# A change to a kernel

A Trainium2 kernel in Tile for eight cores. Each change is traced through the code before it is run; then its result is given, and at the end why.

## The inputs

From the reference program:

~~~python
D_MODEL = 1024
BATCH = 1
SEQ = 1024
DEPTH = 1
HEAD_DIM = 64
NSA_HEADS = 4
NSA_KV_HEADS = 1
NSA_GROUP = NSA_HEADS // NSA_KV_HEADS
CMP_BLOCK = 32
CMP_STRIDE = 16
SEL_BLOCK = 32
SEL_TOPK = 4
WINDOW = 512
FORCE_SCORE = 1.0e4
S5_WIDTH = 256
S5_GROUP = 16
S5_GROUPS = S5_WIDTH // S5_GROUP
S5_STATE = 64
SB_HEADS = 4
D_FF = 2048
CONV_WIDTH = 3
Q_BLOCK = 128
NORM_EPS = 1e-6
NEG_INF = -1e30
N_BRANCHES = 3
NSA_Q = NSA_HEADS * HEAD_DIM
NSA_KV = NSA_KV_HEADS * HEAD_DIM
SB_WIDTH = SB_HEADS * HEAD_DIM
OFF_NSA_Q = 0
OFF_CMP = OFF_NSA_Q + NSA_Q
OFF_SEL = OFF_CMP + 2 * NSA_KV
OFF_WIN = OFF_SEL + 2 * NSA_KV
OFF_NSA_G = OFF_WIN + 2 * NSA_KV
OFF_S5 = OFF_NSA_G + NSA_HEADS * 3
OFF_SB = OFF_S5 + S5_WIDTH
OFF_MG = OFF_SB + 3 * SB_WIDTH
IN_COLS = OFF_MG + N_BRANCHES * D_MODEL
kernel_name = 'hybrid_nsa_s5_stickbreak_convffn'
~~~

The reference program's inputs, by name, type and shape, before any split over the cores:

~~~text
x: bfloat16 [1, 1024, 1024]
norm_mix: bfloat16 [1, 1024]
w_in: bfloat16 [1, 1024, 4748]
nsa_q_gain: bfloat16 [1, 64]
nsa_k_gain: bfloat16 [1, 3, 64]
cmp_pe: bfloat16 [1, 32, 64]
cmp_wk: bfloat16 [1, 1, 32, 64, 64]
cmp_wv: bfloat16 [1, 1, 32, 64, 64]
s5_a_re: bfloat16 [1, 16, 64]
s5_a_im: bfloat16 [1, 16, 64]
s5_log_dt: bfloat16 [1, 16]
s5_b_re: bfloat16 [1, 16, 64, 16]
s5_b_im: bfloat16 [1, 16, 64, 16]
s5_c_re: bfloat16 [1, 16, 16, 64]
s5_c_im: bfloat16 [1, 16, 16, 64]
s5_d: bfloat16 [1, 16, 16]
s5_w_glu: bfloat16 [1, 256, 256]
w_br_nsa: bfloat16 [1, 256, 1024]
w_br_s5: bfloat16 [1, 256, 1024]
w_br_sb: bfloat16 [1, 256, 1024]
w_out: bfloat16 [1, 1024, 1024]
norm_ffn: bfloat16 [1, 1024]
w_up: bfloat16 [1, 1024, 4096]
conv_w: bfloat16 [1, 3, 4096]
conv_b: bfloat16 [1, 4096]
w_down: bfloat16 [1, 2048, 1024]
~~~

## The kernel

This version passes the check below. Parts that the changes do not touch are left out, as marked.

~~~python
import math
import numpy as np
import ml_dtypes
import concourse.bass as bass
import concourse.tile as tile
from concourse import mybir
from concourse.kernels.custom_comms.mesh import tile_mesh_allgather_device, tile_mesh_alltoall_device
F32 = mybir.dt.float32
BF = mybir.dt.bfloat16
AF = mybir.ActivationFunctionType
OP = mybir.AluOpType
AX = mybir.AxisListType
NEG = -1e30
GROUPS = [list(range(8))]
MAGIC = 12582912.0
EPS = 1e-6
SLOPES = [2.0 ** (-2.0 * (i + 1)) for i in range(4)]
PAY = 102
def input_shard_spec():
    g = (None, ("core_a", "core_b", "hbm"), None)
    g4 = (None, ("core_a", "core_b", "hbm"), None, None)
    return {
        "s5_a_re": g, "s5_a_im": g, "s5_log_dt": (None, ("core_a", "core_b", "hbm")),
        "s5_b_re": g4, "s5_b_im": g4, "s5_c_re": g4, "s5_c_im": g4, "s5_d": g,
    }
def _tables():
# ... lines 27 to 68 left out
    qw[2] = qw[3] = np.repeat(SLOPES, 128)
    ident = np.eye(128, dtype=np.float32)
    key = np.arange(128)
    mown_s = np.where((key[None, :] <= q[:, None]) & (key[None, :] // 32 == q[:, None] // 32), 0.0, NEG)
# ... lines 73 to 79 left out
        for p_ in range(128):
            rpl[p_, r, 32 * r + p_ % 32] = 1.0
    shift = np.zeros((128, 130), np.float32)
    shift[np.arange(128), np.arange(128) + 2] = 2.0
    cb = np.concatenate([ident, mown_s, mown_w, mw0, ones, bones, tri, -ones,
                         rpl.reshape(128, 512), shift], axis=1)
    cf = np.zeros((128, 128 + 2 + 262 + 5), np.float32)
    cf[:, 0:128] = ident
    cf[:64, 128] = 1.0
    cf[64:, 129] = 1.0
# ... lines 90 to 93 left out
def kernel(tc, ins, outs):
    nc = tc.nc
    V, S, G, T = nc.vector, nc.scalar, nc.gpsimd, nc.tensor
# ... lines 97 to 105 left out
    d_cf = nc.inline_tensor(cfc, name="cfc")
    from contextlib import ExitStack
    with ExitStack() as es:
        cp = es.enter_context(tc.tile_pool(name="const", bufs=1))
        wst = es.enter_context(tc.tile_pool(name="wst", bufs=5))
        pp = es.enter_context(tc.tile_pool(name="psum", bufs=7, space=bass.MemoryType.PSUM))
        pacc = es.enter_context(tc.tile_pool(name="pacc", bufs=1, space=bass.MemoryType.PSUM))
        def chunk(shape, name):
            return wst.tile(shape, BF, name=name, tag="w")
        def ps(shape, dt=F32, name="ps"):
            return pp.tile(shape, dt, name=name, tag="ps")
        cur = {}
        KEEP = {"cb", "ptf", "gT", "cwT", "hTw", "epst", "onef", "xo", "xh", "Gt", "send", "recv", "oaT"}
        def c1(shape, dt=F32, name=None, tag=None):
            return (cp if name in KEEP else cur["c"]).tile(shape, dt, name=name, **({"tag": tag} if tag else {}))
        def w1(shape, dt=F32, name=None, bufs=None):
            return cur["w"].tile(shape, dt, name=name, tag=name, **({"bufs": bufs} if bufs else {}))
        done = set()
        def need(*names):
            while not all(n in done for n in names):
                yield
        def weave(*gens):
            gens = list(gens)
            while gens:
                for g in list(gens):
                    try:
                        next(g)
                    except StopIteration:
                        gens.remove(g)
        pending, loaded = [], []
        def after(later, earlier, sync=False):
            tc.add_manual_dep(later.ins, earlier.ins.name, mybir.DependencyInfo(
                mybir.DependencyClass.Sync if sync else mybir.DependencyClass.NoSync, mybir.DependencyReason.DATA), reason="order")
        def act(out, in_, func, **kw):
            i = S.activation(out, in_, func, **kw)
            after(i, loaded[-1])
            pending.append(i)
        def table(set_name):
            ld = S.preload_act_table_set(set_name)
            for i in pending + loaded[-1:]:
                after(ld, i)
            pending.clear()
            loaded.append(ld)
        mix = ExitStack()
        cur["c"] = mix.enter_context(tc.tile_pool(name="mix", bufs=1))
        cur["w"] = mix.enter_context(tc.tile_pool(name="mixw", bufs=2))
# ... lines 152 to 154 left out
        cf = c1([128, cfc.shape[1]], F32, "cf")
        nrm = c1([16, 128], BF, "nrm")
        xn = chunk([128, 8, 1024], "xn")
        wraw = chunk([128, 8, 896], "wraw")
        wKC = c1([128, 8, 128], BF, "wKC", tag="t1")
        wK = c1([128, 8, 128], BF, "wK", tag="t2")
        wVU = c1([128, 8, 96], BF, "wVU")
        s5p = c1([128, 3], BF, "s5p")
        s5b = c1([128, 2, 16], BF, "s5b")
# ... lines 164 to 170 left out
        table("natural_log_exp_and_others")
        S.dma_start(out=nrm[0:8, :], in_=ins["norm_mix"][0].rearrange("(k p) -> k p", p=128))
        S.dma_start(out=nrm[8:16, :], in_=ins["norm_ffn"][0].rearrange("(k p) -> k p", p=128))
        S.dma_start(out=s5p[:, 0:1], in_=ins["s5_a_re"][0].rearrange("g p -> (g p)").unsqueeze(1))
        S.dma_start(out=s5p[:, 1:2], in_=ins["s5_a_im"][0].rearrange("g p -> (g p)").unsqueeze(1))
        for g in range(2):
            S.dma_start(out=s5p[64 * g:64 * g + 64, 2:3], in_=ins["s5_log_dt"][0:1, g:g + 1].to_broadcast([64, 1]))
        nc.sync.dma_start(out=cb[:, 0:128], in_=d_cb[:, 0:128])
        for tb in range(8):
            nc.sync.dma_start(out=xn[:, tb, :], in_=x[0, 128 * tb:128 * tb + 128, :])
            if tb == 1:
                nc.sync.dma_start(out=cf[:], in_=d_cf[:, :])
            if tb == 4:
                nc.sync.dma_start(out=wraw[:, :, 256:320], in_=wr[:, :, 256:320])
        nc.sync.dma_start(out=wraw[:, :, 0:256], in_=wr[:, :, 0:256])
        nc.sync.dma_start(out=wraw[:, :, 320:652], in_=wr[:, :, 320:652])
        nc.sync.dma_start(out=cb[:, 128:], in_=d_cb[:, 128:])
        ident = cb[:, 0:128]
        ident4 = ident.unsqueeze(1).to_broadcast([128, 4, 128])
        mown_s, mown_w, mw0 = cb[:, 128:256], cb[:, 256:384], cb[:, 384:512]
        ones, bones, tri, nones = cb[:, 512:640], cb[:, 640:768], cb[:, 768:896], cb[:, 896:1024]
        rpl = cb[:, 1024:1536].rearrange("p (r c) -> p r c", r=4)
        shift = cb[:, 1536:1666]
        identf = cf[:, 0:128]
        nc.sync.dma_start(out=wraw[:, :, 768:832], in_=wr[:, :, bass.ds(908 + hd, 64)])
        nc.sync.dma_start(out=wraw[:, :, 832:896], in_=wr[:, :, bass.ds(1164 + hd, 64)])
        nc.sync.dma_start(out=wraw[:, :, 704:768], in_=wr[:, :, bass.ds(1420 + hd, 64)])
        nc.sync.dma_start(out=wVU[:, :, 64:96], in_=wr[:, :, bass.ds(652 + 32 * pid, 32)])
        G.dma_start(out=s5b[:, 0, :], in_=ins["s5_b_re"][0].rearrange("g p c -> (g p) c"))
        G.dma_start(out=s5b[:, 1, :], in_=ins["s5_b_im"][0].rearrange("g p c -> (g p) c"))
        G.dma_start(out=s5cn[:, 0, :], in_=ins["s5_c_re"][0].rearrange("g c p -> (g c) p"))
        G.dma_start(out=s5cn[:, 1, :], in_=ins["s5_c_im"][0].rearrange("g c p -> (g c) p"))
        for t_ in range(4):
            G.dma_start(out=s5d[32 * t_:32 * t_ + 32, :], in_=ins["s5_d"][0].rearrange("g c -> (g c)").unsqueeze(1))
        G.dma_start(out=g3[:, 0, :], in_=ins["nsa_q_gain"][0:1, :].to_broadcast([128, 64]))
        G.dma_start(out=g3[:, 1:4, :].rearrange("p j d -> p (j d)"),
                    in_=ins["nsa_k_gain"][0].rearrange("j d -> (j d)").unsqueeze(0).to_broadcast([128, 192]))
# ... lines 208 to 238 left out
        VV = c1([128, 12, 2, 65], BF, "VV")
# ... lines 240 to 256 left out
        wglu = wbrg[:, 6:8].rearrange("p a (b e) -> p (a b) e", e=256)
        for t_ in range(4):
            nc.sync.dma_start(out=wglu[32 * t_:32 * t_ + 32], in_=ins["s5_w_glu"][0].rearrange("(r c) e -> c r e", c=32))
        for b, nme in enumerate(("w_br_nsa", "w_br_s5", "w_br_sb")):
            nc.sync.dma_start(out=wbr[:, b], in_=ins[nme][0].rearrange("(k p) c -> p k c", p=128))
        wup = []
        wupr = ins["w_up"][0].rearrange("(k p) (v c) -> p k v c", p=128, v=2)
        def rsq(out, in_, scale, p=128):
            act(out, in_, AF.Ln, bias=epst[0:p, :], scale=scale)
            act(out, out, AF.Exp, scale=-0.5)
        gT = c1([128, 16], F32, "gT")
        cwT = c1([128, 128], F32, "cwT")
        peT = c1([64, 32], BF, "peT")
        gq = c1([128, 3, 64], F32, "gq")
        peT3 = c1([128, 16], BF, "peT3")
        hT = c1([128, 8, 1024], BF, "hT", tag="hT")
        ss = c1([128, 8], F32, "ss")
        rs = c1([128, 8], F32, "rs")
        R = c1([128, 1024], F32, "R")
        U = c1([128, 256], BF, "U")
        shared = {}
        gb = gT[:, 0:8].unsqueeze(2)
        def transposes(hf):
            for k2 in range(4):
                p_ = ps([128, 2, 512], BF)
                for b in range(4):
                    for kk in range(2):
                        T.transpose(p_[:, kk, 128 * b:128 * b + 128], xn[:, 4 * hf + b, 128 * (2 * k2 + kk):128 * (2 * k2 + kk) + 128], ident)
                dst = hT[:, 2 * k2:2 * k2 + 2, 512 * hf:512 * hf + 512]
                if k2 % 2 == 0:
                    S.copy(dst, p_[:])
                else:
                    V.tensor_copy(dst, p_[:])
        def stats(tb, on_act):
            if on_act:
                jk = w1([128, 1024], BF, "sbe")
                S.activation(jk[:], xn[:, tb], AF.Square, accum_out=ss[:, tb:tb + 1])
            else:
                jk = w1([128, 1024], BF, "kct")
                V.scalar_tensor_tensor(jk[:], xn[:, tb], 1.0, xn[:, tb], OP.mult, OP.mult, accum_out=ss[:, tb:tb + 1])
        for tb in range(2):
            stats(tb, tb % 2 == 0)
        sf = c1([128, 3], F32, "sf")
        V.tensor_copy(sf[:], s5p[:])
        are, aim = sf[:, 0:1], sf[:, 1:2]
        act(sf[:, 2:3], sf[:, 2:3], AF.Exp)
        zz = c1([128, 2], F32, "zz")
        V.tensor_scalar(zz[:], sf[:, 0:2], sf[:, 2:3], None, OP.mult)
        turn = c1([128, 1], F32, "turn")
        tr = c1([128, 1], F32, "tr")
        V.tensor_scalar(turn[:], zz[:, 1:2], 1.0 / (2 * math.pi), None, OP.mult)
        V.tensor_scalar(tr[:], turn[:], MAGIC, MAGIC, OP.add, OP.subtract)
        V.tensor_tensor(turn[:], turn[:], tr[:], OP.subtract)
        ph = c1([128, 2, 262], F32, "ph")
        V.tensor_scalar(ph[:, 0], cf[:, 130:392], turn[:], None, OP.mult)
        V.tensor_scalar(ph[:, 1], ph[:, 0], 0.25, None, OP.add)
        for i in range(2):
            rr = w1([128, 262], F32, "f512", bufs=1)
            V.tensor_scalar(rr[:], ph[:, i], MAGIC, MAGIC, OP.add, OP.subtract)
            V.tensor_tensor(ph[:, i], ph[:, i], rr[:], OP.subtract)
        E = c1([128, 5], F32, "E")
        act(E[:], cf[:, 392:397], AF.Exp, scale=zz[:, 0:1])
        table("trig_and_small")
        act(ph[:], ph[:], AF.Sin, scale=6.283184)
        sinT, cosT = ph[:, 0], ph[:, 1]
        table("natural_log_exp_and_others")
        for tb in range(2, 4):
            stats(tb, tb % 2 == 0)
        transposes(0)
        p_ = ps([128, 16], BF)
        T.transpose(p_[:], nrm[:], ident[0:16, 0:16])
        V.tensor_copy(gT[:], p_[:])
        for k in range(8):
            gk = gT[:, k:k + 1]
            V.tensor_scalar(wKC[:, k, 0:64], wraw[:, k, 256:320], gk, None, OP.mult)
            V.scalar_tensor_tensor(wKC[:, k, 64:128], wraw[:, k, 256:320], gk, wKC[:, k, 0:64], OP.mult, OP.subtract)
        for tb in range(4, 8):
            stats(tb, tb != 5)
        transposes(1)
        G.tensor_tensor(wK[:].rearrange("p k (a d) -> p k a d", a=2),
                        wraw[:, :, 384:640].rearrange("p k (a b d) -> p k a b d", a=2, b=2)[:, :, :, 0],
                        gb.unsqueeze(3).to_broadcast([128, 8, 2, 64]), OP.mult)
        PR = c1([128, 5], F32, "PR")
        PI = c1([128, 5], F32, "PI")
        qv = c1([128, 6], F32, "qv")
        Bb = c1([128, 2, 16], F32, "Bb")
        Cc = c1([128, 2, 16], F32, "Cc")
        D = c1([128, 2, 5, 16], F32, "D")
        W = c1([128, 2, 4, 16], F32, "W")
        t5 = c1([128, 4, 5, 16], F32, "t5")
        CA = c1([128, 2, 8, 2, 16], BF, "CA")
        BP = c1([128, 2, 7, 2, 16], BF, "BP")
        WX = c1([128, 2, 4, 2, 16], BF, "WX")
# ... lines 350 to 352 left out
        cdup = c1([32, 2, 2, 64], BF, "cdup")
        def s5_small():
            G.tensor_copy(cdup[:], s5cn[:].unsqueeze(2).to_broadcast([32, 2, 2, 64]))
            G.tensor_tensor(PR[:], E[:], cosT[:, 257:262], OP.mult)
            G.tensor_tensor(PI[:], E[:], sinT[:, 257:262], OP.mult)
            yield
            V.tensor_scalar(qv[:, 0:1], PR[:, 1:2], -1.0, None, OP.add)
            V.tensor_tensor(qv[:, 1:2], are, are, OP.mult)
            V.scalar_tensor_tensor(qv[:, 1:2], aim, aim, qv[:, 1:2], OP.mult, OP.add)
            V.reciprocal(qv[:, 1:2], qv[:, 1:2])
            yield
            V.tensor_tensor(qv[:, 2:3], qv[:, 0:1], are, OP.mult)
            V.scalar_tensor_tensor(qv[:, 2:3], PI[:, 1:2], aim, qv[:, 2:3], OP.mult, OP.add)
            V.tensor_tensor(qv[:, 3:4], qv[:, 0:1], aim, OP.mult)
            V.scalar_tensor_tensor(qv[:, 3:4], PI[:, 1:2], are, qv[:, 3:4], OP.mult, OP.subtract)
            V.tensor_scalar(qv[:, 4:6], qv[:, 2:4], qv[:, 1:2], None, OP.mult)
            yield
            bt = c1([128, 2, 16], F32, "bt")
            V.tensor_scalar(bt[:], s5b[:], qv[:, 5:6], None, OP.mult)
            V.scalar_tensor_tensor(Bb[:, 0], s5b[:, 0], qv[:, 4:5], bt[:, 1], OP.mult, OP.subtract)
            V.scalar_tensor_tensor(Bb[:, 1], s5b[:, 1], qv[:, 4:5], bt[:, 0], OP.mult, OP.add)
            yield
            p_ = ps([128, 2, 32], BF)
            for i in range(2):
                T.transpose(p_[:, i], cdup[:, i].rearrange("p a d -> p (a d)"), ident[0:32, 0:32])
            for g in range(2):
                V.tensor_copy(Cc[64 * g:64 * g + 64], p_[64 * g:64 * g + 64, :, 16 * g:16 * g + 16])
            yield
            def products(vr, vi, n):
                sh = [128, n, 16]
                a = lambda v: v[:, 0:n].unsqueeze(2).to_broadcast(sh)
                b = lambda v: v.unsqueeze(1).to_broadcast(sh)
                for j, (u_, v_) in enumerate(((PR, vr), (PI, vi), (PR, vi), (PI, vr))):
                    G.tensor_tensor(t5[:, j, 0:n], a(u_), b(v_), OP.mult)
            products(Bb[:, 0], Bb[:, 1], 4)
            G.tensor_tensor(W[:, 0], t5[:, 0, 0:4], t5[:, 1, 0:4], OP.subtract)
            G.tensor_tensor(W[:, 1], t5[:, 2, 0:4], t5[:, 3, 0:4], OP.add)
            yield
            sh4 = [128, 2, 2, 16]
            gmb = gm.unsqueeze(1).unsqueeze(3).to_broadcast(sh4)
            for t_ in range(4):
                G.tensor_tensor(WX[:, :, t_], W[:, :, 3 - t_].unsqueeze(2).to_broadcast(sh4), gmb, OP.mult)
            G.tensor_tensor(BP[:, :, 3], Bb[:].unsqueeze(2).to_broadcast(sh4), gmb, OP.mult)
            yield
            products(Cc[:, 0], Cc[:, 1], 5)
            G.tensor_tensor(D[:, 0], t5[:, 0], t5[:, 1], OP.subtract)
            V.scalar_tensor_tensor(D[:, 1], t5[:, 2], -1.0, t5[:, 3], OP.mult, OP.subtract)
            sh5 = [128, 5, 2, 16]
            for i in range(2):
                G.tensor_tensor(CA[:, i, 3:8], D[:, i].unsqueeze(2).to_broadcast(sh5),
                                gm.unsqueeze(1).unsqueeze(3).to_broadcast(sh5), OP.mult)
            done.add("s5s")
        def s5_setup():
            yield from need("K", "s5s")
            W1 = c1([128, 2, 128], BF, "W1")
            p_ = ps([128, 2, 128], BF)
            for i in range(2):
                T.transpose(p_[:, i], WX[:, i].rearrange("p t g c -> p (t g c)"), ident)
            V.tensor_copy(W1[:], p_[:])
            yield
            CAf = CA[:].rearrange("p i t g c -> p i (t g c)")
            BPf = BP[:].rearrange("p i t g c -> p i (t g c)")
            p_ = ps([128, 128])
            for t_ in range(4):
                for i in range(2):
                    o = 32 * (3 - t_)
                    T.matmul(p_[:], BPf[:, i, o:o + 128], CAf[:, i, o:o + 128], start=t_ == 0 and i == 0, stop=t_ == 3 and i == 1)
            dv = c1([128, 1], F32, "dv")
            G.tensor_copy(dv[:], s5d[:])
            TP = c1([128, 128], BF, "TP")
            V.scalar_tensor_tensor(TP[:], identf, dv[:], p_[:], OP.mult, OP.add)
            shared.update(W1=W1, CAf=CAf, TP=TP)
            done.add("s5p")
        hTw = c1([128, 8, 130], BF, "hTw")
        ppe = c1([64, 2, 64], F32, "ppe")
        hlo = c1([128, 8, 128], BF, "hlo", tag="t4")
        KC2 = c1([128, 1024], BF, "KC2")
        VCU = c1([128, 1024], BF, "VCU")
        Vsb = c1([128, 8, 2, 64], BF, "Vsb")
        QT = c1([64, 512], BF, "QT")
        KT = c1([64, 1024], BF, "KT")
        gts = c1([128, 4, 3], F32, "gts")
        def pe_terms():
            p_ = ps([64, 32], BF)
            T.transpose(p_[:], pe2[:], ident[0:32, 0:32])
            V.tensor_copy(peT[:], p_[:])
            p_ = ps([128, 16], BF)
            T.transpose(p_[:], pe3[:], ident[0:16, 0:16])
            V.tensor_copy(peT3[:], p_[:])
            p_ = ps([64, 2, 64])
            for l in range(32):
                T.matmul(p_[0:63, 0], peT[:, l:l + 1].to_broadcast([64, 63]), wk2[0:64, l], start=l == 0, stop=l == 31)
            for a in range(16):
                T.matmul(p_[0:63, 1], peT3[:, a:a + 1].to_broadcast([128, 63]), wv2[:, a], start=a == 0, stop=a == 15)
            V.tensor_copy(ppe[0:63], p_[0:63])
            yield
        def window():
            yield from need("R")
            xTw = c1([128, 8, 130], BF, "xTw", tag="t3")
            Rw = c1([128, 130], F32, "Rw")
            V.tensor_copy(xTw[:, :, 2:130], hT[:, :, bass.ds(128 * pid, 128)])
            V.tensor_copy(xTw[:, :, 0:2], hT[:, :, bass.ds(xrow, 2)])
            V.tensor_copy(Rw[:, 2:130], R[:, bass.ds(128 * pid, 128)])
            V.tensor_copy(Rw[:, 0:2], R[:, bass.ds(xrow, 2)])
            yield
            for k in range(8):
                hf_ = w1([128, 130], F32, "hf_")
                V.scalar_tensor_tensor(hf_[:], xTw[:, k], gT[:, k:k + 1], Rw[:], OP.mult, OP.mult)
                S.copy(hTw[:, k], hf_[:])
                G.tensor_tensor(hlo[:, k], hf_[:, 2:130], hTw[:, k, 2:130], OP.subtract)
                yield
            done.add("win")
            G.tensor_tensor(wraw[:, :, 768:896], wraw[:, :, 768:896], gb.to_broadcast([128, 8, 128]), OP.mult)
            G.tensor_tensor(wVU[:, :, 64:96], wVU[:, :, 64:96], gb.to_broadcast([128, 8, 32]), OP.mult)
            G.tensor_tensor(wVU[:, :, 0:64], wraw[:, :, 320:384], gb.to_broadcast([128, 8, 64]), OP.mult)
            yield
            for a in (448, 576, 704):
                G.tensor_tensor(wraw[:, :, a:a + 64], wraw[:, :, a:a + 64], gb.to_broadcast([128, 8, 64]), OP.mult)
            done.add("fold")
        def proj():
            pkc = []
            for n in range(2):
                c_ = slice(512 * n, 512 * n + 512)
                p_ = ps([128, 512])
                for k in range(8):
                    T.matmul(p_[:], wKC[:, k], hT[:, k, c_], start=k == 0, stop=k == 7)
                pkc.append(p_)
            rsq(rs[:], ss[:], 1.0 / 1024)
            for n in range(2):
                c_ = slice(512 * n, 512 * n + 512)
                p_ = ps([128, 512])
                for b in range(4):
                    T.matmul(p_[:, 128 * b:128 * b + 128], rs[:, 4 * n + b:4 * n + b + 1].to_broadcast([128, 128]), identf, start=True, stop=True)
                if n:
                    V.tensor_copy(R[:, c_], p_[:])
                else:
                    S.copy(R[:, c_], p_[:])
            done.add("R")
            yield
            for n in range(2):
                c_ = slice(512 * n, 512 * n + 512)
                p_ = pkc[n]
                t_ = w1([128, 512], F32, "kct")
                V.tensor_tensor(t_[:], p_[:], R[:, c_], OP.mult)
                S.copy(KC2[0:64, c_], t_[0:64])
                d_ = w1([128, 512], F32, "kd", bufs=1)
                V.tensor_tensor(d_[64:128, :], t_[0:64], KC2[0:64, c_], OP.subtract)
                V.tensor_tensor(KC2[64:128, c_], d_[64:128, :], t_[64:128], OP.add)
                yield
            done.add("kc")
            yield from pe_terms()
            for n in range(2):
                c_ = slice(512 * n, 512 * n + 512)
                p_ = ps([128, 512])
                for k in range(8):
                    T.matmul(p_[:], wK[:, k], hT[:, k, c_], start=k == 0, stop=k == 7)
                kt_ = w1([128, 512], F32, "kct")
                V.tensor_tensor(kt_[:], p_[:], R[:, c_], OP.mult)
                sq = w1([128, 512], BF, "sq", bufs=1)
                S.activation(sq[:], kt_[:], AF.Square)
# ... lines 513 to 515 left out
                rk = w1([128, 512], F32, "kd", bufs=1)
                rsq(rk[:], p2[:], 1.0 / 64)
                yield
                V.tensor_tensor(Ksel[0:64, c_], kt_[0:64, :], rk[0:64, :], OP.mult)
                G.tensor_tensor(Kwin[64:128, 512 + 512 * n:1024 + 512 * n], kt_[64:128, :], rk[64:128, :], OP.mult)
                yield
            V.tensor_copy(KWl[64:128, :], Kwin[64:128, bass.ds(128 * pid, 640)])
            V.tensor_copy(Kown[0:64, :], Ksel[0:64, bass.ds(128 * pid, 128)])
            V.tensor_copy(Kown[96:128, :], Ksel[96:128, bass.ds(128 * pid, 128)])
            done.add("K")
            yield
            yield from need("win")
            pq = ps([128, 268])
            for k in range(8):
                T.matmul(pq[:, 0:256], hTw[:, k, 2:130], wraw[:, k, 0:256], start=k == 0, stop=False)
            for k in range(8):
                T.matmul(pq[:, 0:256], hlo[:, k], wraw[:, k, 0:256], start=False, stop=k == 7)
            for k in range(8):
                T.matmul(pq[:, 256:268], hTw[:, k, 2:130], wraw[:, k, 640:652], start=k == 0, stop=k == 7)
            shared["pq"] = pq
            done.add("q")
            yield
            yield from need("fold")
            QTf = c1([64, 512, 2], BF, "QTf", tag="t4")
            for n in range(2):
                c_ = slice(512 * n, 512 * n + 512)
                p_ = ps([128, 512])
                for k in range(8):
                    T.matmul(p_[:], wraw[:, k, 768:896], hT[:, k, c_], start=k == 0, stop=k == 7)
                V.scalar_tensor_tensor(QTf[:, 256 * n:256 * n + 256].rearrange("p a b -> p (a b)"), p_[0:64, :], 0.125, R[0:64, c_], OP.mult, OP.mult)
                V.tensor_tensor(KT[:, c_], p_[64:128, :], R[64:128, c_], OP.mult)
                yield
            G.tensor_copy(QT[:].unsqueeze(2), QTf[:, :, bass.ds(pid % 2, 1)])
            done.add("sb")
            yield
            for n in range(2):
                c_ = slice(512 * n, 512 * n + 512)
                p_ = ps([128, 512])
                for k in range(8):
                    T.matmul(p_[0:96, :], wVU[:, k], hT[:, k, c_], start=k == 0, stop=k == 7)
                V.tensor_tensor(VCU[0:64, c_], p_[0:64, :], R[0:64, c_], OP.mult)
                for t_ in range(4):
                    V.tensor_tensor(U[32 * t_:32 * t_ + 32, 128 * n:128 * n + 128],
                                    p_[64:96, :].rearrange("p (j t) -> p t j", t=4)[:, t_],
                                    R[64:96, c_].rearrange("p (j t) -> p t j", t=4)[:, t_], OP.mult)
                yield
            G.tensor_copy(VCU[64:128, 0:1023], VCU[0:64, 1:1024])
            done.add("U")
            for t2 in range(4):
                p_ = ps([128, 2, 192])
                for a in range(2):
                    tb = 2 * t2 + a
                    hb = hT[:, :, 128 * tb:128 * tb + 128]
                    for k in range(8):
                        T.matmul(p_[:, a], hb[:, k],
                                 wraw[:, k, 384:768].rearrange("p (v e d) -> p v e d", v=3, e=2)[:, :, 1], start=k == 0, stop=k == 7)
                for a in range(2):
                    tb = 2 * t2 + a
                    S.activation(VV[:, 4 + tb, :, 0:64], p_[:, a, 0:128].rearrange("p (b d) -> p b d", b=2), AF.Copy, scale=rs[:, tb:tb + 1])
                    V.tensor_scalar(Vsb[:, tb], p_[:, a, 128:192].unsqueeze(1).to_broadcast([128, 2, 64]), rs[:, tb:tb + 1], None, OP.mult)
                yield
            G.tensor_copy(VVl[:], VV[:, bass.ds(pid, 5)])
            shared["pta"] = c1([128, 16, 512], BF, "pta", tag="hT")
            done.add("V")
        oaT = c1([128, 2, 130], BF, "oaT")
        oacc = c1([128, 4, 64], F32, "oacc")
        send = c1([128, 8, PAY], BF, "send")
        recv = c1([128, 8, PAY], BF, "recv")
        G.memset(send[:], 0.0)
        def branch(Q, rowp, natural, own, ownmask, ttiles, vsrc, gi, nm):
            mx = c1([128, 4, 3], F32, "mx" + nm)
            ns = len(natural)
            for h in range(4):
                for i, (rhs, m) in enumerate(natural):
                    p_ = ps([128, 512])
                    if m is not None:
                        T.matmul(p_[:, 0:128], ident, m, start=True, stop=False, skip_group_check=True)
                    T.matmul(p_[:], Q[:, 128 * h:128 * h + 128], rhs, start=m is None, stop=True, skip_group_check=True)
                    V.tensor_reduce(mx[:, h, i:i + 1], p_[:], AX.X, OP.max)
                    yield
            p_ = ps([128, 4, 128])
            for h in range(4):
                T.matmul(p_[:, h], Q[:, 128 * h:128 * h + 128], own, start=True, stop=False)
                T.matmul(p_[:, h], ident, ownmask, start=False, stop=True)
            V.tensor_reduce(mx[:, :, ns:ns + 1].rearrange("p h o -> p (h o)"), p_[:], AX.X, OP.max)
            yield
            m4 = c1([128, 4], F32, "m4" + nm)
            V.tensor_reduce(m4[:], mx[:, :, 0:ns + 1], AX.X, OP.max, negate=True)
            dg = w1([128, 4, 128], BF, "dg", bufs=1)
            V.tensor_tensor(dg[:], ident.unsqueeze(1).to_broadcast([128, 4, 128]), m4[:].unsqueeze(2).to_broadcast([128, 4, 128]), OP.mult)
            yield
            p_ = ps([1, 512])
            T.matmul(p_[:], ones[:, 0:1], dg[:].rearrange("p h q -> p (h q)"), start=True, stop=True)
            V.tensor_copy(Q[rowp:rowp + 1, :], p_[:])
            yield
            yield from need("V")
            pts = []
            pta = shared["pta"][:, 0:5] if nm == "w" else shared["pta"][:, 5:14]
            for i, (lhs, m) in enumerate(ttiles):
                p_ = ps([128, 512])
                T.matmul(p_[:], lhs, Q[:], start=True, stop=m is None)
                if m is not None:
                    T.matmul(p_[:], m, ident4, start=False, stop=True)
                pt = pta[:, i]
# ... lines 620 to 633 left out
        def nsa_q():
            yield from need("q")
            pq = shared["pq"]
            qsq = w1([128, 256], F32, "t256", bufs=1)
            S.activation(qsq[:], pq[:, 0:256], AF.Square)
            qss = c1([128, 4], F32, "qss")
            V.tensor_reduce(qss[:], qsq[:].rearrange("p (h d) -> p h d", h=4), AX.X, OP.add)
            rsq(qss[:], qss[:], 1.0 / 64)
            yield
            qn = c1([128, 4, 64], F32, "qn")
            V.tensor_tensor(qn[:], pq[:, 0:256].rearrange("p (h d) -> p h d", h=4), qss[:].unsqueeze(2).to_broadcast([128, 4, 64]), OP.mult)
            V.tensor_scalar(gts[:].rearrange("p a b -> p (a b)"), pq[:, 256:268], -1.0, 80.0, OP.mult, OP.min)
            act(gts[:], gts[:], AF.Exp)
            q3 = c1([128, 4, 2, 64], BF, "q3", tag="t6")
            qc = c1([128, 4, 64], F32, "qc", tag="t5")
            bc4 = lambda j: gq[:, j:j + 1].to_broadcast([128, 4, 64])
            V.tensor_tensor(qc[:], qn[:], bc4(0), OP.mult)
            G.tensor_tensor(q3[:, :, 1], qn[:], bc4(2), OP.mult)
            G.tensor_tensor(q3[:, :, 0], qn[:], bc4(1), OP.mult)
            yield
            QC = c1([64, 512], F32, "QC")
            p_ = ps([64, 512])
            for h in range(4):
                T.transpose(p_[:, 128 * h:128 * h + 128], qc[:, h], identf)
            S.copy(QC[:], p_[:])
            shared["QC"] = QC
            G.tensor_scalar(gts[:], gts[:], 1.0, None, OP.add)
            V.reciprocal(gts[:], gts[:])
            yield
            p_ = ps([128, 512], BF)
            for h in range(4):
                T.transpose(p_[:, 128 * h:128 * h + 128], q3[:, h].rearrange("p a d -> p (a d)"), ident)
            V.tensor_copy(Qwin[64:128, :], p_[64:128, :])
            V.tensor_copy(Qsel[0:64, :], p_[0:64, :])
            done.add("Q")
        def nsa_c():
            yield from need("kc")
            kcr = KC2[:].rearrange("p (n b) -> p b n", b=16)
            vcr = VCU[:].rearrange("p (n b) -> p b n", b=16)
            pk = ps([64, 64])
            for l in range(32):
                T.matmul(pk[0:63, :], kcr[:, l % 16, l // 16:l // 16 + 63], wk2[:, l], start=l == 0, stop=l == 31)
            kcs = c1([64, 64], F32, "kcs")
            V.tensor_tensor(kcs[0:63, :], pk[0:63, :], ppe[0:63, 0], OP.add)
            kss = c1([64, 1], F32, "kss")
            jk2 = w1([64, 64], F32, "jk2", bufs=1)
            S.activation(jk2[0:63, :], kcs[0:63, :], AF.Square, accum_out=kss[0:63, :])
            rsq(kss[0:63, :], kss[0:63, :], 1.0 / 64, p=63)
            kcn = c1([64, 64], F32, "kcn")
            G.memset(kcn[:], 0.0)
# ... lines 684 to 687 left out
            KC = c1([64, 64], F32, "KC")
            V.tensor_copy(KC[:], p_[:])
            yield from need("Q")
            QC = shared["QC"]
            pcs = ps([128, 4, 64])
# ... lines 693 to 697 left out
            V.tensor_reduce(cm[:], cs[:], AX.X, OP.max)
            V.tensor_tensor(cs[:], cs[:], cm[:].unsqueeze(2).to_broadcast([128, 4, 64]), OP.subtract)
            act(cs[:], cs[:], AF.Exp)
            yield
# ... lines 702 to 709 left out
            P = c1([128, 66], F32, "P")
# ... lines 711 to 729 left out
            p_ = ps([32, 128], BF)
            T.transpose(p_[:], smk[:], ident)
            V.tensor_copy(Qsel[64:96, :].rearrange("p (h q) -> p h q", h=4), p_[:].unsqueeze(1).to_broadcast([32, 4, 128]))
            done.add("sel")
            yield
            yield from need("U")
# ... lines 736 to 752 left out
            done.add("oacc")
        def nsa_w():
            yield from need("K", "Q")
            for _ in branch(Qwin, 0, [(KWl[:, 0:512], mw0)], KWl[:, 512:640], mown_w,
                            [(KWl[:, 128 * i:128 * i + 128], mw0 if i == 0 else (mown_w if i == 4 else None)) for i in range(5)],
                            [VVl[:, i, 1] for i in range(5)], 2, "w"):
                yield
            done.add("w")
        def nsa_s():
            yield from need("K", "Q", "sel")
            for _ in branch(Qsel, 96, [(Ksel[:, 0:512], None), (Ksel[:, 512:1024], None)], Kown[:], mown_s,
                            [(Ksel[:, 128 * i:128 * i + 128], None) for i in range(8)] + [(Kown[:], mown_s)],
                            [VV[:, 4 + i, 0] for i in range(8)] + [VVl[:, 4, 0]], 1, "s"):
                yield
            yield from need("w", "oacc")
            oab = c1([128, 256], BF, "oab")
            V.tensor_copy(oab[:].rearrange("p (h d) -> p h d", h=4), oacc[:])
            p_ = ps([128, 2, 128], BF)
            for i in range(2):
                T.transpose(p_[:, i], oab[:, 128 * i:128 * i + 128], ident)
            V.tensor_copy(oaT[:, :, 2:130], p_[:])
            V.tensor_copy(send[:, :, 98:102].rearrange("p s (a b) -> p s a b", a=2),
                          oaT[:, :, 128:130].unsqueeze(1).to_broadcast([128, 8, 2, 2]))
        def sb():
            yield from need("sb")
            sps = {}
            A = c1([128, 512], BF, "sbA")
            G.memset(A[:], 0.0)
            pos = pacc.tile([128, 512], F32, name="pos", tag="acc")
            def first(kt):
                c0 = 128 * (kt // 2)
                N = 512 - c0
                p_ = ps([128, 512])
                T.matmul(p_[:, 0:N], KT[:, 128 * kt:128 * kt + 128], QT[:, c0:512], start=True, stop=True)
                e = w1([128, 512], F32, "sbe")
                V.tensor_scalar(e[:, 0:N], p_[:, 0:N], 40.0, None, OP.min)
                act(e[:, 0:N], e[:, 0:N], AF.Exp)
                act(e[:, 0:N], e[:, 0:N], AF.Ln, bias=onef[:])
                yield
                sp = c1([128, N], BF, f"sp{kt}")
                V.tensor_tensor(sp[:, 0:N], p_[:, 0:N], e[:, 0:N], OP.max)
                G.tensor_tensor(sp[:, 0:128], sp[:, 0:128], ptb[:, 128 * (kt % 2):128 * (kt % 2) + 128], OP.mult)
                sps[kt] = sp
            def second(kt):
                c0 = 128 * (kt // 2)
                N = 512 - c0
                p_ = ps([128, 512])
                T.matmul(p_[:, 0:N], KT[:, 128 * kt:128 * kt + 128], QT[:, c0:512], start=True, stop=False)
                if kt < 7:
                    T.matmul(p_[:, 0:N], nones, A[:, c0:512], start=False, stop=False)
                T.matmul(p_[:, 0:N], tri, sps[kt][:, 0:N], start=False, stop=True)
                if kt > 0:
                    G.tensor_tensor(A[:, c0:512], A[:, c0:512], sps[kt][:, 0:N], OP.add)
                w = w1([128, 512], BF, "sw")
                act(w[:, 0:N], p_[:, 0:N], AF.Exp)
                yield
                V.scalar_tensor_tensor(w[:, 0:128], w[:, 0:128], 1.0, ptb[:, 128 * (kt % 2):128 * (kt % 2) + 128], OP.min, OP.mult)
                if N > 128:
                    V.tensor_scalar(w[:, 128:N], w[:, 128:N], 1.0, None, OP.min)
                T.matmul(pos[:, c0:512], Vsb[:, kt].rearrange("p a d -> p (a d)"), w[:, 0:N], start=kt == 7, stop=kt == 0, skip_group_check=True)
            yield from first(7)
            yield from first(6)
            yield from need("V")
            for kt in range(7, -1, -1):
                if kt > 1:
                    yield from first(kt - 2)
                    yield
                yield from second(kt)
                yield
            posr = pos[:].rearrange("p (s i) -> p s i", s=8)
            S.copy(send[:, :, 34:98], posr)
            S.copy(send[:, 1:8, 33:34], posr[:, 0:7, 63:64])
        def s5_main():
            yield from need("U", "s5p")
            W1, CAf, TP = (shared[k] for k in ("W1", "CAf", "TP"))
            pv = ps([128, 2, 256])
            for i in range(2):
                T.matmul(pv[:, i], W1[:, i], U[:], start=True, stop=True)
            ta = c1([128, 2, 256], F32, "s5ta", tag="t1")
            tb_ = c1([128, 2, 256], F32, "s5tb", tag="t2")
            cj, sj = cosT[:, 1:257], sinT[:, 1:257]
            V.tensor_tensor(ta[:], pv[:], cj.unsqueeze(1).to_broadcast([128, 2, 256]), OP.mult)
            V.tensor_tensor(tb_[:], pv[:], sj.unsqueeze(1).to_broadcast([128, 2, 256]), OP.mult)
            yield
            G.tensor_tensor(ta[:, 0], ta[:, 0], tb_[:, 1], OP.add)
            G.tensor_tensor(ta[:, 1], ta[:, 1], tb_[:, 0], OP.subtract)
            yield
            ww = c1([128, 2, 257], F32, "ww", tag="t3")
            V.memset(ww[:, :, 0:1], 0.0)
            for i in range(2):
                V.tensor_tensor_scan(ww[:, i, 1:257], E[:, 4:5].to_broadcast([128, 256]), ta[:, i], 0.0, OP.mult, OP.add)
                yield
            cj, sj = cosT[:, 0:256], sinT[:, 0:256]
            G.tensor_tensor(ta[:], ww[:, :, 0:256], cj.unsqueeze(1).to_broadcast([128, 2, 256]), OP.mult)
            V.tensor_tensor(tb_[:], ww[:, :, 0:256], sj.unsqueeze(1).to_broadcast([128, 2, 256]), OP.mult)
            yield
            SS = c1([128, 2, 256], BF, "SS")
            G.tensor_tensor(SS[:, 0], ta[:, 0], tb_[:, 1], OP.subtract)
            G.tensor_tensor(SS[:, 1], ta[:, 1], tb_[:, 0], OP.add)
            yield
            yield
            py = ps([128, 256])
            T.matmul(py[:], TP[:], U[:], start=True, stop=False)
            for i in range(2):
                T.matmul(py[:], CAf[:, i, 128:256], SS[:, i], start=False, stop=i == 1)
            ysb = c1([128, 256], F32, "ysb")
            V.tensor_copy(ysb[:], py[:])
            shared["ysb"] = ysb
        Gt = c1([128, 8, 3, 130], BF, "Gt")
        def gates():
            yield from need("q")
            for b in range(3):
                for d0 in (0, 3, 6):
                    nd = min(3, 8 - d0)
                    p_ = ps([128, 3, 130])
                    for d in range(nd):
                        dt = d0 + d
                        for k in range(8):
                            T.matmul(p_[:, d], wmg[b][:, k, 128 * dt:128 * dt + 128], hTw[:, k], start=k == 0, stop=k == 7)
                    S.copy(Gt[:, d0:d0 + nd, b], p_[:, 0:nd])
                    yield
        def misc():
            p_ = ps([128, 128], BF)
            T.transpose(p_[:], cwn[:], ident)
            V.tensor_copy(cwT[:], p_[:])
            yield
        for j in range(3):
            G.tensor_tensor(gq[:, j], g3[:, 0], g3[:, 1 + j], OP.mult)
        G.tensor_scalar(gq[:], gq[:], 0.125, None, OP.mult)
        weave(proj(), window(), nsa_q(), nsa_c(), nsa_s(), nsa_w(), sb(), s5_small(), s5_setup(), s5_main(), gates())
        weave(misc())
        wout = chunk([128, 8, 1024], "wout")
        nc.sync.dma_start(out=wout[:], in_=ins["w_out"][0].rearrange("(k p) c -> p k c", p=128))
        for j in range(3):
            t = chunk([128, 8, 2, 512], f"wup{j}")
            for v in range(2):
                nc.sync.dma_start(out=t[:, :, v, :], in_=wupr[:, :, v, 512 * j:512 * j + 512])
            wup.append(t)
        table("gelu_apprx_tanh_and_others")
        act(send[:, :, 1:33], shared["ysb"][:].rearrange("p (s j) -> p s j", s=8), AF.Gelu_apprx_tanh)
        V.tensor_copy(send[:, 1:8, 0:1], send[:, 0:7, 32:33])
        tile_mesh_alltoall_device(tc, recv[:], send[:], replica_groups=GROUPS)
        for b in range(3):
            act(Gt[:, :, b], Gt[:, :, b], AF.Tanh, scale=0.5)
        mix.close()
        cur["c"] = es.enter_context(tc.tile_pool(name="post", bufs=1, reuse_waits="tile"))
        cur["w"] = es.enter_context(tc.tile_pool(name="postw", bufs=2, reuse_waits="tile"))
        late = []
        t = c1([128, 8, 2, 512], BF, "wup3")
        for v in range(2):
            late.append(nc.sync.dma_start(out=t[:, :, v, :], in_=wupr[:, :, v, 1536:2048]))
        wup.append(t)
# ... lines 905 to 917 left out
        for e_ in range(2):
            sl = slice(64 * e_, 64 * e_ + 64)
            for a in range(2):
                V.tensor_copy(ocT[sl, a], rv[sl, a, e_])
        YD = c1([128, 8, 4, 33], BF, "YD")
        G.memset(YD[:], 0.0)
        for t_ in range(4):
            sl = slice(32 * t_, 32 * t_ + 32)
            G.tensor_copy(YD[sl, :, t_, :], recv[sl, :, 0:33])
        YDf = YD[:].rearrange("p r t j -> p r (t j)")
        obT = c1([128, 2, 132], BF, "obT")
# ... lines 929 to 941 left out
        MT = c1([128, 8, 130], BF, "MT")
# ... lines 943 to 955 left out
        for dt in range(8):
            cs_ = slice(128 * dt, 128 * dt + 128)
            p_ = ps([128, 130])
            T.matmul(p_[:, 0:2], xh[:, cs_], shift[0:2, 2:4], start=True, stop=False, skip_group_check=True)
# ... lines 960 to 1001 left out
~~~

## The check

Each version is built for the chip and then run in the instruction-level simulator with its race detector on. The run must end, and the outputs must be finite and agree with the reference within bounds. A version can fail by a data race, a semaphore race, a deadlock, NaN or inf, wrong values, a read of memory that it has not written, or a refusal by the build. The simulator fills memory that was never written with NaN and refuses most reads of bytes that still belong to an earlier tile. Tile gives a tile its slot at its first write; tiles of one tag take their slots in the order in which the code first writes them, while other ready work may be reordered; a deadlock over slots is found when the kernel is built. The race detector takes semaphore waits and drains, with what follows from them, as order. Queue order serves between TensorE's matmuls and transposes, except in the row-tile case below; on another engine it does not order a compute instruction's write after an earlier compute instruction's read, whatever the distance. It also counts as data races, when nothing orders them, two engines on one PSUM bank and 32-partition quadrant, reads included; two matmuls from different row tiles of one tiling mode into one bank and quadrant; and two Pool instructions in which different Q7 cores both read or both write the same 16 partitions, the cores being counted from each operand's start partition. A wait on an engine's compute instruction covers its earlier compute instructions. Most reads of SBUF or PSUM bytes last written under another tensor's name are refused, padding included.

## Change 1, to the kernel above

~~~diff
--- before.py
+++ after.py
@@ -294,8 +294,21 @@
             else:
                 jk = w1([128, 1024], BF, "kct")
                 V.scalar_tensor_tensor(jk[:], xn[:, tb], 1.0, xn[:, tb], OP.mult, OP.mult, accum_out=ss[:, tb:tb + 1])
-        for tb in range(2):
+        for tb in range(4):
             stats(tb, tb % 2 == 0)
+        transposes(0)
+        rsq(rs[:, 0:4], ss[:, 0:4], 1.0 / 1024)
+        p_ = ps([128, 16], BF)
+        T.transpose(p_[:], nrm[:], ident[0:16, 0:16])
+        V.tensor_copy(gT[:], p_[:])
+        for k in range(8):
+            gk = gT[:, k:k + 1]
+            V.tensor_scalar(wKC[:, k, 0:64], wraw[:, k, 256:320], gk, None, OP.mult)
+            V.scalar_tensor_tensor(wKC[:, k, 64:128], wraw[:, k, 256:320], gk, wKC[:, k, 0:64], OP.mult, OP.subtract)
+        for tb in range(4, 8):
+            stats(tb, tb != 5)
+        transposes(1)
+        rsq(rs[:, 4:8], ss[:, 4:8], 1.0 / 1024)
         sf = c1([128, 3], F32, "sf")
         V.tensor_copy(sf[:], s5p[:])
         are, aim = sf[:, 0:1], sf[:, 1:2]
@@ -320,19 +333,6 @@
         act(ph[:], ph[:], AF.Sin, scale=6.283184)
         sinT, cosT = ph[:, 0], ph[:, 1]
         table("natural_log_exp_and_others")
-        for tb in range(2, 4):
-            stats(tb, tb % 2 == 0)
-        transposes(0)
-        p_ = ps([128, 16], BF)
-        T.transpose(p_[:], nrm[:], ident[0:16, 0:16])
-        V.tensor_copy(gT[:], p_[:])
-        for k in range(8):
-            gk = gT[:, k:k + 1]
-            V.tensor_scalar(wKC[:, k, 0:64], wraw[:, k, 256:320], gk, None, OP.mult)
-            V.scalar_tensor_tensor(wKC[:, k, 64:128], wraw[:, k, 256:320], gk, wKC[:, k, 0:64], OP.mult, OP.subtract)
-        for tb in range(4, 8):
-            stats(tb, tb != 5)
-        transposes(1)
         G.tensor_tensor(wK[:].rearrange("p k (a d) -> p k a d", a=2),
                         wraw[:, :, 384:640].rearrange("p k (a b d) -> p k a b d", a=2, b=2)[:, :, :, 0],
                         gb.unsqueeze(3).to_broadcast([128, 8, 2, 64]), OP.mult)
@@ -459,7 +459,7 @@
                 hf_ = w1([128, 130], F32, "hf_")
                 V.scalar_tensor_tensor(hf_[:], xTw[:, k], gT[:, k:k + 1], Rw[:], OP.mult, OP.mult)
                 S.copy(hTw[:, k], hf_[:])
-                G.tensor_tensor(hlo[:, k], hf_[:, 2:130], hTw[:, k, 2:130], OP.subtract)
+                V.tensor_tensor(hlo[:, k], hf_[:, 2:130], hTw[:, k, 2:130], OP.subtract)
                 yield
             done.add("win")
             G.tensor_tensor(wraw[:, :, 768:896], wraw[:, :, 768:896], gb.to_broadcast([128, 8, 128]), OP.mult)
@@ -477,16 +477,10 @@
                 for k in range(8):
                     T.matmul(p_[:], wKC[:, k], hT[:, k, c_], start=k == 0, stop=k == 7)
                 pkc.append(p_)
-            rsq(rs[:], ss[:], 1.0 / 1024)
-            for n in range(2):
-                c_ = slice(512 * n, 512 * n + 512)
                 p_ = ps([128, 512])
                 for b in range(4):
                     T.matmul(p_[:, 128 * b:128 * b + 128], rs[:, 4 * n + b:4 * n + b + 1].to_broadcast([128, 128]), identf, start=True, stop=True)
-                if n:
-                    V.tensor_copy(R[:, c_], p_[:])
-                else:
-                    S.copy(R[:, c_], p_[:])
+                S.copy(R[:, c_], p_[:])
             done.add("R")
             yield
             for n in range(2):
@@ -500,7 +494,6 @@
                 V.tensor_tensor(KC2[64:128, c_], d_[64:128, :], t_[64:128], OP.add)
                 yield
             done.add("kc")
-            yield from pe_terms()
             for n in range(2):
                 c_ = slice(512 * n, 512 * n + 512)
                 p_ = ps([128, 512])
@@ -523,7 +516,7 @@
             V.tensor_copy(Kown[0:64, :], Ksel[0:64, bass.ds(128 * pid, 128)])
             V.tensor_copy(Kown[96:128, :], Ksel[96:128, bass.ds(128 * pid, 128)])
             done.add("K")
-            yield
+            yield from pe_terms()
             yield from need("win")
             pq = ps([128, 268])
             for k in range(8):
~~~

### Trace

1. The diff, hunk by hunk.
 - Hunk 1 (setup): `stats` for blocks 0 to 3, `transposes(0)`, the `gT` transpose, the `wKC` fold, `stats` for blocks 4 to 7 and `transposes(1)` move ahead of the `sf`/`ph`/`E` chain. Two half calls of `rsq` on `rs`/`ss` columns 0:4 and 4:8 are added. Tags touched: "sbe", "kct", PSUM "ps".
 - Hunk 2: the old copies of those lines go.
 - Hunk 3 (`window`): `hlo[:, k]` is written by VectorE in place of Pool.
 - Hunk 4 (`proj`): the full `rsq` goes, the two loops merge, and both `R` copies go to ScalarE.
 - Hunk 5: `yield from pe_terms()` leaves its place after `done.add("kc")`.
 - Hunk 6: `yield from pe_terms()` replaces the bare `yield` after `done.add("K")`.

2. Hunks 1 and 2, sources. `transposes(0)` reads `xn[:, 0..3]` and `ident`, both loaded by `nc.sync` DMAs traced earlier. The fold reads `wraw[:, :, 256:320]`, loaded at `tb == 4`, and `gT`, written by the copy just above it. `nrm` is loaded by two ScalarE DMAs over rows 0:8 and 8:16. Every printed source is traced before its reader. `rsq` also reads `epst`, whose write is not printed; its line cannot be placed, and no finding rests on it.

3. Hunks 1 and 2, `rs` and `ss`. Does the first half `rsq` read a column not yet written? `stats` for tb = 0, 1, 2, 3 writes `ss[:, 0:1]` to `ss[:, 3:4]`, and then `rsq(rs[:, 0:4], ss[:, 0:4], ...)` follows. The loop `range(4, 8)` writes columns 4 to 7 before the second call. The scale 1/1024 fits 1024 summed squares, so all eight columns of `rs` hold what the single call produced. This closes.

4. Activation tables. Could the new `act` calls run under the trig set? `rsq` uses Ln and Exp while `loaded[-1]` is the first `natural_log_exp_and_others` load, and `table("trig_and_small")` orders its load after every instruction in `pending`, the four new ones among them. The Trainium skill's ScalarE page says that this set holds both exp and ln. The edges run only from earlier to later instructions, so they make no cycle. This closes.

5. Tags and PSUM in setup. "kct" and "sbe" tiles are [128,1024] bf16, 2048 bytes, two slots each, and each use is over within its own call. One transpose tile is [128,2,512] bf16, 2 KiB, one bank. Each is copied out before its slot is needed again, by ScalarE for even `k2` and VectorE for odd. No held tile is awaited by its own release.

6. Hunk 3. `hlo[:, k] = hf_[:, 2:130] - hTw[:, k, 2:130]` now has two SBUF inputs on VectorE, both starting at partition 0, so the differing-quadrant condition in the Trainium skill's VectorE page is not met. `hf_` comes from VectorE and `hTw` from ScalarE in the two lines above; Tile supplies both waits. Output is bf16 as before. This closes.

7. Hunk 4. First trip n = 0: `p_` takes eight matmuls and is appended to `pkc`; a second `p_` takes four matmuls with `rs` columns 0 to 3; ScalarE copies it to `R[:, 0:512]`. Trip n = 1 uses columns 4 to 7 and `R[:, 512:1024]`. Four "ps" tiles are made, two retained in `pkc`, against seven slots. Rebinding `p_` leaves the list entry alone. `done.add("R")` still follows both copies. This closes.

8. Hunks 5 and 6, who consumes what `pe_terms` makes. Its last write is `V.tensor_copy(ppe[0:63], p_[0:63])`. The printed reader is in `nsa_c`: `V.tensor_tensor(kcs[0:63, :], pk[0:63, :], ppe[0:63, 0], OP.add)`. That generator waits only with `yield from need("kc")`, and there is no yield between that and the addition. Is `ppe` still written before the reader is traced?

9. Running `weave` by hand; in each round `proj` goes first and `nsa_c` fourth.
 - Round 1: `proj` traces the projections and `R`, then yields.
 - Round 2: the `KC2` loop, n = 0.
 - Round 3: the `KC2` loop, n = 1.
 - Round 4, before: `proj` resumes, adds "kc", enters `pe_terms`, writes `ppe` and yields; `nsa_c` then reads a written `ppe`.
 - Round 4, after: `proj` adds "kc", goes straight into the K loop for n = 0, and yields after the Square of `kt_`. In the same round `nsa_c` finds "kc" in `done`, traces 32 matmuls into `pk` and the addition that reads `ppe[0:63, 0]`.
 - Rounds 5 to 9: the second and third yields of n = 0, then the three yields of n = 1.
 - Round 10: `KWl`, `Kown`, `done.add("K")`, and only now `pe_terms`.
 The read is therefore traced six rounds before the only printed write.

10. Could something restore the order? Tile derives dependencies from the order in which instructions are traced. A read traced first makes the later copy a write after a read, which pushes the write behind the read and never the reverse. `ppe = c1([64, 2, 64], F32, "ppe")` has its own tag in a one-slot pool and no printed memset. Lines 513 to 515 of `proj` are left out; they stand between the Square of `kt_` and the `rsq` of `p2`, and no printed line suggests a `ppe` write. So `ppe[0:63, 0]` is read with nothing in it.

11. The rest of the move. `peT`, `peT3`, `wk2` and `wv2` serve inside `pe_terms` or come from earlier loads. The second `ppe` half, `ppe[0:63, 1]`, has no printed reader; any in the part of `nsa_c` left out behind `yield from need("U")` would follow "U", which is set after round 10. The bare yield that left is matched by the yield at the end of `pe_terms`. Nothing else breaks here.

12. Weighing. The setup move, the VectorE `hlo` and the merged `R` loop all close. The single fault is the moved `pe_terms`: the flag "kc" also stood for `ppe`, and it is now raised before `ppe` exists. This follows from the tracing order, so it holds on every schedule. Slots are given at the first write, so the reader meets a tile without written bytes; the fault is an unwritten read rather than a race, since Tile sees the read as the earlier access. NaN would be a consequence of that read. The forecast is a read of never-written memory.

Verdict before the run: it reads memory that it has not written, or goes out of bounds (chance of passing: 4 in 100).

### Result

The version read memory that it had not written, or went out of bounds.

~~~text
concourse.bass_interp.WorkerFailure: Worker process crashed during simulation: 1 (exit code 1), 2 (exit code 1), 3 (exit code 1), 4 (exit code 1), 5 (exit code 1), 6 (exit code 1), 7 (exit code 1), 8 (exit code 1)
Worker 1 raised RuntimeError: Attempt to read data for sbuf tensor ppe_410 (id: 81) accessed memory that's uninitialized
(The other workers' errors are in this exception's `raised`, and on stderr.)
~~~

## Trying a fix

Steps 8 to 10 found this fault: the uninitialized sbuf tensor ppe_410 is the `ppe` that `nsa_c` adds into `kcs` after waiting only for "kc". A repair can make that reader wait for `pe_terms`, wherever it stands; its own flag keeps the move.

~~~diff
--- before.py
+++ after.py
@@ -446,4 +446,5 @@
                 T.matmul(p_[0:63, 1], peT3[:, a:a + 1].to_broadcast([128, 63]), wv2[:, a], start=a == 0, stop=a == 15)
             V.tensor_copy(ppe[0:63], p_[0:63])
+            done.add("ppe")
             yield
         def window():
@@ -661,5 +662,5 @@
             done.add("Q")
         def nsa_c():
-            yield from need("kc")
+            yield from need("kc", "ppe")
             kcr = KC2[:].rearrange("p (n b) -> p b n", b=16)
             vcr = VCU[:].rearrange("p (n b) -> p b n", b=16)
~~~

`nsa_c` now resumes in round 10, after `proj` has traced the copy into `ppe`, so the addition becomes a read after a write. `pe_terms` waits for no flag, so `weave` cannot stall there, and `nsa_c` still arrives before "Q". No tile is added and `pk` is held across no yield. What remains is a second fault in the moved setup, `epst` or a race, that the crash hid; the trace shows none printed. Chance of passing: 87 in 100.

The patched version passed the check.

The pass confirms the cause and shows no second fault in `epst` or a race; the patched version was not run on a chip. The patch cures the fault: the read is now traced after the copy. It gives up tracing the 32 `pk` matmuls in round 4; they are now traced in round 10. A separate wait just before the addition could keep them early, with `pk` then held across yields. No run tested the setup, `hlo` or `R` hunks alone.

## Why change 1 failed

Tile takes its dependencies from the order in which instructions are traced, so a copy traced after its reader is held behind that reader. In the passing kernel `yield from pe_terms()` stood right after `done.add("kc")`, with no yield between, and `proj` runs before `nsa_c` in each `weave` round; that adjacency was the protection.

A chip would be harmed: the program itself adds whatever SBUF holds there to `kcs`, so the compressed keys come out wrong (not run).

The trace in hindsight. Steps 8 to 10 decided it. The message settles step 10's doubt about the left-out lines 513 to 515: nothing there writes the buffer in time. Step 1 is wrong in a detail that nothing rests on: only the `stats` of blocks 2 and 3, of the first four, move ahead of the `sf`/`ph`/`E` chain, since those of blocks 0 and 1 already stood there. Step 2 leaves `epst` open; the refused addition also reads `pk`, which needs `KC2`, `R` and `rs`, so both `rsq` calls had already read `epst` without a refusal. The pass of the patched version, which leaves both calls where change 1 put them, agrees.

To carry over. When a block moves inside one of several interleaved generators, list each buffer it writes and check that every reader is still traced after that write. For a reader in another generator, waiting for a flag raised after the write, directly or through other flags, ensures this; an earlier flag may have covered the buffer only by adjacency.
